# A change to a kernel

A Trainium2 kernel in Tile for eight cores. Each change is traced through the code before it is run; then its result is given, and at the end why.

## The inputs

From the reference program:

~~~python
D_MODEL = 1024
BATCH = 1
SEQ = 256
DEPTH = 1
MEM_LEN = 256
NORM_EPS = 1e-6
SSD_HEAD_DIM = 64
SSD_HEADS = D_MODEL // SSD_HEAD_DIM
SSD_INNER = SSD_HEADS * SSD_HEAD_DIM
SSD_GROUPS = 4
SSD_HEADS_PER_GROUP = SSD_HEADS // SSD_GROUPS
SSD_STATE = 128
SSD_CONV = 4
SSD_CHUNK = 128
SSD_CONV_CH = SSD_INNER + 2 * SSD_GROUPS * SSD_STATE
FOX_HEAD_DIM = 128
FOX_HEADS = D_MODEL // FOX_HEAD_DIM
FOX_INNER = FOX_HEADS * FOX_HEAD_DIM
Q_BLOCK = 128
N_BRANCH = 2
IN_SPLITS = (SSD_INNER, SSD_CONV_CH, SSD_HEADS, FOX_INNER, FOX_INNER, FOX_INNER, FOX_HEADS, N_BRANCH * D_MODEL)
IN_COLS = sum(IN_SPLITS)
X_HEADS = 4
X_HEAD_DIM = D_MODEL // X_HEADS
N_EXPERTS = 32
TOP_K = 4
D_EXPERT = D_MODEL
SWIGLU_ALPHA = 1.702
SWIGLU_LIMIT = 7.0
EXPERT_BLOCK = 128
kernel_name = 'hybrid_ssd_fox_moe_layer'
~~~

The reference program's inputs, by name, type and shape, before any split over the cores:

~~~text
x: bfloat16 [1, 256, 1024]
mem: bfloat16 [1, 256, 1024]
norm_mix_g: bfloat16 [1, 1024]
w_in: bfloat16 [1, 1024, 8216]
conv_w: bfloat16 [1, 4, 2048]
conv_b: bfloat16 [1, 2048]
dt_bias: bfloat16 [1, 16]
a_log: bfloat16 [1, 16]
d_skip: bfloat16 [1, 16]
ssd_norm_g: bfloat16 [1, 1024]
w_ssd_branch: bfloat16 [1, 1024, 1024]
b_forget: bfloat16 [1, 8]
w_fox_branch: bfloat16 [1, 1024, 1024]
b_gates: bfloat16 [1, 2, 1024]
w_out: bfloat16 [1, 1024, 1024]
norm_cross_g: bfloat16 [1, 1024]
norm_mem_g: bfloat16 [1, 1024]
w_cross_q: bfloat16 [1, 1024, 1024]
w_cross_kv: bfloat16 [1, 1024, 2048]
w_cross_o: bfloat16 [1, 1024, 1024]
norm_ffn_g: bfloat16 [1, 1024]
w_router: bfloat16 [1, 1024, 32]
b_router: bfloat16 [1, 32]
w_expert_in: bfloat16 [1, 32, 1024, 2048]
b_expert_in: bfloat16 [1, 32, 2048]
w_expert_out: bfloat16 [1, 32, 1024, 1024]
b_expert_out: bfloat16 [1, 32, 1024]
norm_final_g: bfloat16 [1024]
~~~

## The kernel

This version passes the check below. Parts that the changes do not touch are left out, as marked.

~~~python
import contextlib
from concourse import mybir
import concourse.bass as bass
from concourse.alu_op_type import AluOpType as A
AF = mybir.ActivationFunctionType
BF = mybir.dt.bfloat16
F16 = mybir.dt.float16
F32 = mybir.dt.float32
CORES = ("core_a", "core_b", "hbm")
G8 = [list(range(8))]
NEG = -1.0e30
EPS = 1e-6
def input_shard_spec():
    return {
        "w_ssd_branch": (None, None, CORES),
        "w_fox_branch": (None, None, CORES),
        "w_out": (None, None, CORES),
        "w_cross_q": (None, None, ("core_a", "core_b")),
        "w_cross_o": (None, None, CORES),
        "w_expert_in": (None, CORES, None, None),
        "b_expert_in": (None, CORES, None),
        "w_expert_out": (None, CORES, None, None),
# ... lines 23 to 30 left out
def kernel(tc, ins, outs):
# ... lines 32 to 34 left out
    pid = nc.partition_id()
    spid = pid
    uid = [0]
    def nm(p):
        uid[0] += 1
        return f"{p}{uid[0]}"
    bulk = []
    DEPTH = 4
    def after(a, b):
        tc.add_manual_dep(a.ins, b.ins.name, mybir.DependencyInfo(mybir.DependencyClass.Sync, mybir.DependencyReason.DATA), reason="bound the bulk loads in flight")
    def bulk_load(dst, src):
        d = sp.dma_start(out=dst, in_=src)
        if len(bulk) >= DEPTH:
            after(d, bulk[-DEPTH])
        bulk.append(d)
    RING = 14
    stack = contextlib.ExitStack()
    def gather_all(i, dst, src, pattern, sizes=None):
        inc = cc.remote_dma_broadcast_einops(dst, src, remote_sem=cc.sems[i], repeat=pattern, sizes=sizes)
        cc.wait_inc(cc.sems[i], inc, acquire=[dst])
    with (
        tc.sbuf_pool(name="cst", bufs=1) as cst,
        tc.sbuf_pool(name="wex", bufs=1) as wex,
# ... lines 58 to 60 left out
    ):
        def bank(cols, dt=F32):
            return pp.tile([128, cols], dt, tag="b", name=nm("ps"))
        TAGS = {
# ... lines 65 to 67 left out
            "mall": "S3", "fo": "S3",
            "uT": "S7", "xgT": "S7",
            "mem_sb": "S8", "wqT": "S8", "un": "S8",
            "pin": "S9", "mT": "S9", "part": "S9",
            "sendb": "S10", "mqk": "S10", "sq2": "S10",
            "usq0": "R1", "msq0": "R1", "sgf": "R1",
            "usq1": "R2", "msq1": "R2", "sqf": "R2",
            "diag": "D1", "hA": "D1",
            "raw": "D2", "PG": "D2",
            "xbc": "D3", "P1": "D3",
            "th": "D4", "sqh": "D4", "glt0": "D4",
# ... lines 79 to 83 left out
            "qk": "D12", "aT3": "D12",
            "tg": "D10", "ysb0": "D10",
            "mg": "D11", "ysb1": "D11",
            "yo": "D10",
        }
        def T(shape, dt, name):
            return sb.tile(shape, dt, name=name, tag=TAGS.get(name, name))
        def ring(shape):
            return wex.tile(shape, BF, tag="w", name=nm("w"), bufs=RING)
        wm = cst.tile([128, 512], BF, name="wm")
        dve.memset(wm[:], 0.0)
        x_sb = T([128, 2, 1024], BF, "x_sb")
        xv = ins["x"][0].rearrange("(t p) d -> p t d", p=128)
        sp.dma_start(out=x_sb[:, 0], in_=xv[:, 0])
        act.dma_start(out=x_sb[:, 1], in_=xv[:, 1])
        g8 = T([8, 128], BF, "g8")
        act.dma_start(out=g8[:], in_=ins["norm_mix_g"][0].rearrange("(k p) -> k p", p=128))
        w_in = ins["w_in"][0]
        def wseg(dst, col):
            bulk_load(dst, w_in[:, col].rearrange("(k p) c -> p k c", p=128))
        grp = spid // 2
        rA = ring([128, 4, 8, 128])
        w_bc, w_fs = rA[:, 0:2], rA[:, 2:4]
        cwr = T([15, 128], BF, "cwr")
        cb = T([1, 3, 128], BF, "cb")
        brow = T([1, 3], BF, "brow")
        prm = T([128, 4], BF, "prm")
        w_dtf = T([128, 8, 3], BF, "w_dtf")
        w_r = T([128, 8, 32], BF, "w_r")
        wseg(w_bc[:, 0], bass.ds(grp * 128 + 2048, 128))
        for i, off in enumerate((spid * 128, grp * 128 + 1024, grp * 128 + 1536)):
            sp.dma_start(out=cwr[i * 4 : i * 4 + 4], in_=ins["conv_w"][0, :, bass.ds(off, 128)])
        sp.dma_start(out=cwr[12:13], in_=ins["ssd_norm_g"][0:1, :])
        sp.dma_start(out=cwr[13:15], in_=ins["b_gates"][0])
        wseg(w_bc[:, 1], bass.ds(grp * 128 + 2560, 128))
        wseg(w_dtf[:, :, 0:2], bass.ds(spid * 2 + 3072, 2))
        wseg(w_dtf[:, :, 2:3], bass.ds(spid + 6160, 1))
        w_blk = [ring([128, 8, 512]) for _ in range(2)]
        blk = spid * 1024 + ((spid + 5) // 8) * 16 + ((spid + 2) // 8) * 8
        for h in range(2):
            for k in range(0, 8, 2):
                bulk_load(w_blk[h][:, k : k + 2], w_in[k * 128 : (k + 2) * 128, bass.ds(blk + h * 512, 512)].rearrange("(k p) c -> p k c", p=128))
        mem_sb = T([128, 2, 1024], BF, "mem_sb")
        bulk_load(mem_sb[:], ins["mem"][0].rearrange("(t p) d -> p t d", p=128))
        w_kv = ring([128, 8, 512])
        wkv = ins["w_cross_kv"][0].rearrange("(k p) c -> p k c", p=128)
        bulk_load(w_kv[:, :, 0:256], wkv[:, :, bass.ds(grp * 256, 256)])
        bulk_load(w_kv[:, :, 256:512], wkv[:, :, bass.ds(grp * 256 + 1024, 256)])
        bulk_load(w_fs[:, 0], ins["w_ssd_branch"][0].rearrange("(p k) c -> p k c", p=128))
        bulk_load(w_fs[:, 1], ins["w_fox_branch"][0].rearrange("(p k) c -> p k c", p=128))
        rE = ring([128, 4096])
        w_q = rE[:, 0:2048].rearrange("p (k c) -> p k c", k=8)
        w_out = rE[:, 2048:3072].rearrange("p (k c) -> p k c", k=8)
        w_o = rE[:, 3072:4096].rearrange("p (k c) -> p k c", k=8)
        bulk_load(w_out, ins["w_out"][0].rearrange("(p k) c -> p k c", p=128))
        xc = T([128, 2, 128], BF, "xc")
        bulk_load(w_q, ins["w_cross_q"][0].rearrange("(k p) c -> p k c", p=128))
        bulk_load(w_o.rearrange("p (h c) n -> p h c n", h=4), ins["w_cross_o"][0].rearrange("(h p c) n -> p h c n", h=4, c=2))
        bulk_load(w_r, ins["w_router"][0].rearrange("(k p) c -> p k c", p=128))
        b1t = T([128, 4, 128], BF, "b1t")
        dve.memset(b1t[:], 0.0)
        sp.dma_start(out=b1t[0:16], in_=ins["b_expert_in"][0].rearrange("e (c p) -> c e p", p=128))
        b2t = T([4, 1024], BF, "b2t")
        sp.dma_start(out=b2t[:], in_=ins["b_expert_out"][0])
        gfin = T([32, 1024], BF, "gfin")
        sp.dma_start(out=gfin[:], in_=ins["norm_final_g"][None, :].to_broadcast([32, 1024]))
        def const(shape, dt, name):
            return cst.tile(shape, dt, name=name)
        id16 = const([128, 128], F16, "id16")
        pool.memset(id16[:], 0.0)
        pool.affine_select(out=id16[:], in_=id16[:], compare_op=A.not_equal, fill=1.0, base=0, pattern=[[-1, 128]], channel_multiplier=1)
        mhalf = const([128, 2], F32, "mhalf")
        pool.memset(mhalf[:], -0.5)
        pool.dma_start(out=brow[:, 0:2], in_=ins["dt_bias"][0:1, :])
        pool.dma_start(out=brow[:, 2:3], in_=ins["b_forget"][0:1, :])
        for i, off in enumerate((spid * 128, grp * 128 + 1024, grp * 128 + 1536)):
            pool.dma_start(out=cb[:, i], in_=ins["conv_b"][0:1, bass.ds(off, 128)])
        eps4 = const([128, 1], F32, "eps4")
        pool.memset(eps4[:], 4 * EPS)
        idb = const([128, 128], BF, "idb")
        dve.tensor_copy(idb[:], id16[:])
        pw0 = bank(512)
        for _ in range(9):
            pe.matmul(pw0[:], lhsT=wm[:, 0:128], rhs=wm[:], start=True, stop=True)
        gcol = T([128, 32], F32, "gcol")
        pg8 = bank(8, BF)
        pe.transpose(pg8[:], g8[:], idb[0:8, 0:8])
        dve.tensor_copy(gcol[:, 0:8], pg8[:])
        def norm_transpose(src, gc, name, late=()):
            ss = T([128, 2], F32, name + "ss")
            dgx = T([128, 2, 128], F16, name + "dgx")
            dstT = T([128, 8, 256], F16, name + "T")
            sq0 = T([128, 1024], BF, name + "sq0")
            sq1 = T([128, 1024], BF, name + "sq1")
            s0 = act.activation(sq0[:], src[:, 0], AF.Square, accum_out=ss[:, 0:1])
            s1 = dve.scalar_tensor_tensor(out=sq1[:], in0=src[:, 1], scalar=1.0, in1=src[:, 1], op0=A.mult, op1=A.mult, accum_out=ss[:, 1:2])
            if late:
                after(s0, late[0])
                after(s1, late[1])
            dve.tensor_scalar(out=ss[:], in0=ss[:], scalar1=1.0 / 1024, scalar2=EPS, op0=A.mult, op1=A.add)
            pool.tensor_tensor(out=ss[:], in0=ss[:], in1=mhalf[:], op=A.pow)
            for t in range(2):
                dve.tensor_scalar(out=dgx[:, t], in0=id16[:], scalar1=ss[:, t : t + 1], scalar2=None, op0=A.mult)
            for h in range(2):
                for t in range(2):
                    pt = bank(512)
                    for k in range(4):
                        kk = h * 4 + k
                        pe.matmul(pt[:, k * 128 : (k + 1) * 128], lhsT=src[:, t, kk * 128 : (kk + 1) * 128], rhs=dgx[:, t], start=(k == 0), stop=(k == 3))
                    if h == 1 and t == 0:
                        for k in range(4):
                            act.activation(dstT[:, 4 + k, 0:128], pt[:, k * 128 : (k + 1) * 128], AF.Copy, scale=gcol[:, gc + 4 + k : gc + 5 + k])
                    else:
                        dve.tensor_tensor(
                            out=dstT[:, h * 4 : h * 4 + 4, t * 128 : (t + 1) * 128],
                            in0=pt[:].rearrange("p (k f) -> p k f", k=4),
                            in1=gcol[:, gc + h * 4 : gc + h * 4 + 4].unsqueeze(2).to_broadcast([128, 4, 128]),
                            op=A.mult,
                        )
            return dstT
        uT = norm_transpose(x_sb, 0, "u")
        pool.dma_start(out=prm[:, 0:2], in_=ins["a_log"][0:1, :].to_broadcast([128, 2]))
        pool.dma_start(out=prm[:, 2:4], in_=ins["d_skip"][0:1, :].to_broadcast([128, 2]))
        uone = const([128, 256], BF, "uone")
        pool.memset(uone[:], 1.0)
        pool.affine_select(out=uone[:, 0:128], in_=uone[:, 0:128], compare_op=A.is_ge, fill=0.0, base=0, pattern=[[1, 128]], channel_multiplier=-1)
        U, ONE = uone[:, 0:128], uone[:, 128:256]
        mge = const([128, 128], BF, "mge")
        pool.memset(mge[:], 0.0)
        pool.affine_select(out=mge[:], in_=mge[:], compare_op=A.is_ge, fill=NEG, base=0, pattern=[[1, 128]], channel_multiplier=-1)
        mle = const([128, 128], BF, "mle")
        pool.memset(mle[:], 0.0)
        pool.affine_select(out=mle[:], in_=mle[:], compare_op=A.is_ge, fill=NEG, base=0, pattern=[[-1, 128]], channel_multiplier=1)
        sgn = const([128, 2, 3], F32, "sgn")
        pool.memset(sgn[:, :, 0:2], 1.0)
        pool.memset(sgn[:, :, 2:3], -1.0)
        g24 = T([24, 128], BF, "g24")
        for i, n in enumerate(("norm_mem_g", "norm_cross_g", "norm_ffn_g")):
            pool.dma_start(out=g24[i * 8 : i * 8 + 8], in_=ins[n][0].rearrange("(k p) -> k p", p=128))
        b_r = T([128, 32], BF, "b_r")
        pool.dma_start(out=b_r[:], in_=ins["b_router"][0:1, :].to_broadcast([128, 32]))
        iot = const([128, 64], F16, "iot")
        pool.iota(iot[:], pattern=[[1, 64]], base=1, channel_multiplier=0, allow_small_or_imprecise_dtypes=True)
        fold = const([128, 2, 32], F16, "fold")
        pool.memset(fold[:], 0.0)
        f16 = const([128, 16], F32, "f16")
        dve.reduce_sum(out=f16[:], in_=id16[:].rearrange("p (r a) -> p a r", r=8), axis=mybir.AxisListType.X)
        for i in range(2):
            dve.tensor_copy(fold[:, i, 16 * i : 16 * i + 16], f16[:])
        gsel = const([128, 4, 32], BF, "gsel")
        pool.memset(gsel[:], 1.0 / 16)
        pool.affine_select(out=gsel[:], in_=gsel[:], compare_op=A.is_ge, fill=0.0, base=0, pattern=[[-32, 4], [0, 32]], channel_multiplier=1)
        pool.affine_select(out=gsel[:], in_=gsel[:], compare_op=A.is_ge, fill=0.0, base=31, pattern=[[32, 4], [0, 32]], channel_multiplier=-1)
        thr = const([128, 3], F32, "thr")
        for i in range(3):
            pool.memset(thr[:, i : i + 1], 64.5 * (i + 1))
        ind = const([128, 4, 2, 2, 64], BF, "ind")
        pool.memset(ind[:], 0.0)
        pool.affine_select(out=ind[:], in_=ind[:], compare_op=A.not_equal, fill=1.0, base=0, pattern=[[-2, 4], [-8, 2], [-1, 2], [0, 64]], channel_multiplier=1)
        sel2 = const([4, 4, 64], BF, "sel2")
        pool.memset(sel2[:], 0.0)
        pool.affine_select(out=sel2[:], in_=sel2[:], compare_op=A.not_equal, fill=1.0, base=0, pattern=[[-1, 4], [0, 64]], channel_multiplier=1)
        id8 = const([128, 128], F16, "id8")
        dve.tensor_scalar(out=id8[:], in0=id16[:], scalar1=0.125, scalar2=None, op0=A.mult)
        id2 = const([128, 128], BF, "id2")
        dve.tensor_scalar(out=id2[:], in0=id16[:], scalar1=2.0, scalar2=None, op0=A.mult)
        dve.tensor_copy(xc[:], x_sb[:, :, bass.ds(pid * 128, 128)])
        cwc = T([128, 15], F32, "cwc")
        pcw = bank(15, BF)
        pe.transpose(pcw[:], cwr[:], idb[0:15, 0:15])
        dve.tensor_copy(cwc[:, 0:13], pcw[:, 0:13])
        dve.tensor_scalar(out=cwc[:, 13:15], in0=pcw[:, 13:15], scalar1=0.5, scalar2=None, op0=A.mult)
        ssa = T([128, 2, 256], BF, "ssa")
        yall = T([128, 8, 256], F16, "yall")
        fall = T([128, 8, 256], F16, "fall")
        mall = T([128, 8, 256], F16, "mall")
        h1h = T([128, 8, 128], F16, "h1h")
        oall = T([128, 8, 256], F16, "oall")
        h2a = T([128, 8, 256], F16, "h2a")
        pin = T([128, 8, 256], F16, "pin")
        cc = stack.enter_context(tc.collective(replica_groups=G8, shared_outs=[ssa[:], yall[:], fall[:], mall[:], h1h[:], oall[:], h2a[:], pin[:]], sems=8))
        v_sb = T([128, 2, 128], F16, "v_sb")
        v3 = T([128, 2, 3], F32, "v3")
        pvd = bank(6)
        for t in range(2):
            o = pvd[:, t * 3 : t * 3 + 3]
            pe.matmul(o, lhsT=uone[0:1, 128:256], rhs=brow[:], start=True, stop=False)
            for k in range(8):
                pe.matmul(o, lhsT=uT[:, k, t * 128 : (t + 1) * 128], rhs=w_dtf[:, k], start=False, stop=(k == 7))
        dve.tensor_tensor(out=v3[:], in0=pvd[:].rearrange("p (t j) -> p t j", t=2), in1=sgn[:], op=A.mult)
        raw = T([128, 3, 259], F16, "raw")
        pool.memset(raw[:, :, 0:3], 0.0)
        xbc = T([128, 3, 256], F16, "xbc")
        for i in (1, 2):
            ps = bank(256)
            for k in range(8):
                pe.matmul(ps[:], lhsT=w_bc[:, i - 1, k], rhs=uT[:, k], start=(k == 0), stop=(k == 7))
            (dve.tensor_copy if i == 1 else act.copy)(raw[:, i, 3:259], ps[:])
        sendb = T([128, 8, 256], F16, "sendb")
        for d in range(8):
            ps = bank(256)
            for k in range(8):
                pe.matmul(ps[:], lhsT=w_blk[d // 4][:, k, (d % 4) * 128 : (d % 4 + 1) * 128], rhs=uT[:, k], start=(k == 0), stop=(k == 7))
            (act.copy if d % 2 else dve.tensor_copy)(sendb[:, d], ps[:])
        inc7 = cc.remote_dma_broadcast_einops(pin[:], sendb[:], remote_sem=cc.sems[7], rearrange="R p S f -> S p R f")
        cc.wait_inc(cc.sems[7], inc7, acquire=[pin[:]])
        coef = T([128, 2, 3], F32, "coef")
        dve.memset(coef[:], -1.0)
        ea = T([128, 2], F32, "ea")
        act.activation(ea[:], prm[:, 0:2], AF.Exp)
        for t in range(2):
            dve.tensor_scalar(out=coef[:, t, 0:2], in0=ea[:], scalar1=-1.0, scalar2=None, op0=A.mult)
        nab = T([128, 2, 3], F32, "nab")
        dve.scalar_tensor_tensor(out=nab[:], in0=v3[:], scalar=-1.0, in1=v3[:], op0=A.mult, op1=A.min)
        act.activation(nab[:], nab[:], AF.Exp)
        act.activation(nab[:], nab[:], AF.Ln, bias=1.0)
        dum = T([128, 2], F32, "dum")
        act.activation(dum[:], nab[:, 0, 0:2], AF.Exp)
        sp3 = T([128, 2, 3], F32, "sp3")
        dve.scalar_tensor_tensor(out=sp3[:], in0=v3[:], scalar=0.0, in1=nab[:], op0=A.max, op1=A.add)
        a3 = T([128, 2, 3], F32, "a3")
        dve.tensor_tensor(out=a3[:], in0=sp3[:], in1=coef[:], op=A.mult)
        ahl = T([128, 2, 2, 3], BF, "ahl")
        dve.tensor_copy(ahl[:, :, 0], a3[:])
        dve.tensor_tensor(out=ahl[:, :, 1], in0=a3[:], in1=ahl[:, :, 0], op=A.subtract)
        dt8 = T([128, 2, 2], F32, "dt8")
        dve.tensor_scalar(out=dt8[:], in0=sp3[:, :, 0:2], scalar1=0.125, scalar2=None, op0=A.mult)
# ... lines 311 to 313 left out
        dve.tensor_copy(nfh[:, :, 0], sf[:])
        dve.tensor_tensor(out=nfh[:, :, 1], in0=sf[:], in1=nfh[:, :, 0], op=A.subtract)
        diag = T([128, 3, 4, 128], BF, "diag")
        for i in range(3):
            for j in range(4):
                dve.tensor_scalar(out=diag[:, i, j], in0=idb[:], scalar1=cwc[:, i * 4 + j : i * 4 + j + 1], scalar2=None, op0=A.mult)
        did = T([128, 2, 128], BF, "did")
        dsk = T([128, 2], F32, "dsk")
        dve.tensor_scalar(out=dsk[:], in0=prm[:, 2:4], scalar1=0.5, scalar2=None, op0=A.mult)
        for h in range(2):
            dve.tensor_scalar(out=did[:, h], in0=idb[:], scalar1=dsk[:, h : h + 1], scalar2=None, op0=A.mult)
        th = T([128, 3, 256], F32, "th")
        def conv(i):
            pc = bank(256)
            pe.matmul(pc[:], lhsT=cb[:, i], rhs=uone[0:1, 128:256].unsqueeze(1).to_broadcast([1, 2, 128]), start=True, stop=False)
            for j in range(4):
                pe.matmul(pc[:], lhsT=diag[:, i, j], rhs=raw[:, i, j : j + 256], start=False, stop=(j == 3))
            act.activation(th[:, i], pc[:], AF.Tanh, scale=0.5)
            dve.scalar_tensor_tensor(out=xbc[:, i], in0=th[:, i], scalar=1.0, in1=pc[:], op0=A.add, op1=A.mult)
        conv(1)
# ... lines 334 to 343 left out
        pcb = bank(384)
        pe.matmul(pcb[:, 0:256], lhsT=xbc[:, 1, 0:128], rhs=xbc[:, 2], start=True, stop=True)
        pe.matmul(pcb[:, 256:384], lhsT=xbc[:, 1, 128:256], rhs=xbc[:, 2, 128:256], start=True, stop=True)
        def ab(t, i, j):
            return ahl[:, t, i, j : j + 1].to_broadcast([128, 128])
        Gm = T([128, 2, 384], F16, "Gm")
        Ld = T([128, 2, 384], F32, "Ld")
        for h in range(2):
            pd = bank(384)
            pe.matmul(pd[:, 0:256], lhsT=ab(0, 0, h), rhs=uone[:], start=True, stop=False)
            pe.matmul(pd[:, 0:256], lhsT=ab(0, 1, h), rhs=uone[:], start=False, stop=False)
            pe.matmul(pd[:, 128:256], lhsT=ab(1, 0, h), rhs=U, start=False, stop=False)
            pe.matmul(pd[:, 128:256], lhsT=ab(1, 1, h), rhs=U, start=False, stop=False)
            pe.matmul(pd[:, 0:128], lhsT=idb[:], rhs=mge[:], start=False, stop=True)
            pe.matmul(pd[:, 256:384], lhsT=ab(0, 0, h), rhs=ONE, start=True, stop=False)
            pe.matmul(pd[:, 256:384], lhsT=ab(0, 1, h), rhs=ONE, start=False, stop=False)
            pe.matmul(pd[:, 256:384], lhsT=ab(1, 0, h), rhs=U, start=False, stop=False)
            pe.matmul(pd[:, 256:384], lhsT=ab(1, 1, h), rhs=U, start=False, stop=False)
            pe.matmul(pd[:, 256:384], lhsT=idb[:], rhs=mge[:], start=False, stop=True)
            act.activation(Ld[:, h, 0:256], pd[:, 0:256], AF.Exp, bias=nacol[:, 0, h : h + 1])
            act.activation(Ld[:, h, 256:384], pd[:, 256:384], AF.Exp, bias=nacol[:, 1, h : h + 1])
            dve.scalar_tensor_tensor(out=Gm[:, h, 0:256], in0=Ld[:, h, 0:256], scalar=dt8[:, 0, h : h + 1], in1=pcb[:, 0:256], op0=A.mult, op1=A.mult)
            dve.scalar_tensor_tensor(out=Gm[:, h, 256:384], in0=Ld[:, h, 256:384], scalar=dt8[:, 1, h : h + 1], in1=pcb[:, 256:384], op0=A.mult, op1=A.mult)
        dve.tensor_copy(raw[:, 0, 3:259], pin[:, 1])
        conv(0)
        pf = T([128, 2, 256], F16, "pf")
        mx = T([128, 2], F32, "mx")
        sm = T([128, 2], F32, "sm")
        nf = lambda t, i: nfh[:, t, i : i + 1].to_broadcast([128, 128])
        for t in range(2):
            w = 128 * (t + 1)
            s = bank(256)
            pe.matmul(s[:, 0:w], lhsT=pin[:, 3, t * 128 : (t + 1) * 128], rhs=pin[:, 4, 0:w], start=True, stop=False)
            for i in range(2):
                pe.matmul(s[:, 0:w], lhsT=nf(0, i), rhs=uone[:, 0:w], start=False, stop=False)
            if t == 1:
                for i in range(2):
                    pe.matmul(s[:, 128:256], lhsT=nf(1, i), rhs=U, start=False, stop=False)
            pe.matmul(s[:, t * 128 : w], lhsT=idb[:], rhs=mle[:], start=False, stop=True)
            dve.reduce_max(out=mx[:, t : t + 1], in_=s[:, 0:w], axis=mybir.AxisListType.X)
            dve.tensor_scalar(out=mx[:, t : t + 1], in0=mx[:, t : t + 1], scalar1=-(128.0 ** -0.5), scalar2=None, op0=A.mult)
            act.activation(pf[:, t, 0:w], s[:, 0:w], AF.Exp, bias=mx[:, t : t + 1], scale=128.0 ** -0.5, accum_out=sm[:, t : t + 1])
            dve.reciprocal(sm[:, t : t + 1], sm[:, t : t + 1])
            dve.tensor_scalar(out=pf[:, t, 0:w], in0=pf[:, t, 0:w], scalar1=sm[:, t : t + 1], scalar2=None, op0=A.mult)
        pvt = bank(256, F16)
        for t in range(2):
            pe.transpose(pvt[:, t * 128 : (t + 1) * 128], pin[:, 5, t * 128 : (t + 1) * 128], id16[:])
        act.copy(v_sb[:], pvt[:].rearrange("p (t f) -> p t f", t=2))
        thz = T([128, 256], F32, "thz")
        zs = T([128, 256], F32, "zs")
        act.activation(thz[:], pin[:, 0], AF.Tanh, scale=0.5)
        dve.scalar_tensor_tensor(out=zs[:], in0=thz[:], scalar=1.0, in1=pin[:, 0], op0=A.add, op1=A.mult)
        xt_ps = bank(256, F16)
        for t in range(2):
            pe.transpose(xt_ps[:, t * 128 : (t + 1) * 128], xbc[:, 0, t * 128 : (t + 1) * 128], id16[:])
        xtok = T([128, 2, 128], F16, "xtok")
        act.copy(xtok[:], xt_ps[:].rearrange("p (t f) -> p t f", t=2))
        ptT = bank(384, F16)
        pT = T([128, 384], F16, "pT")
        po = bank(256)
        pe.transpose(ptT[:, 0:128], pf[:, 0, 0:128], id16[:])
        pe.transpose(ptT[:, 128:256], pf[:, 1, 0:128], id16[:])
        pe.transpose(ptT[:, 256:384], pf[:, 1, 128:256], id16[:])
        dve.tensor_copy(pT[:], ptT[:])
        pe.matmul(po[:], lhsT=v_sb[:, 0], rhs=pT[:, 0:256], start=True, stop=False)
        pe.matmul(po[:, 128:256], lhsT=v_sb[:, 1], rhs=pT[:, 256:384], start=False, stop=True)
        yf = T([128, 256], F16, "yf")
        dve.tensor_copy(yf[:], po[:])
        gather_all(2, fall[:], yf[:], "R (a b) f -> S (R a) b f", {"b": 8})
        py = [bank(256), bank(256)]
        for h in range(2):
            hs = slice(h * 64, h * 64 + 64)
            o = py[h]
            pe.matmul(o[hs, :], lhsT=xtok[:, 0, hs], rhs=Gm[:, h, 0:256], start=True, stop=False)
            pe.matmul(o[hs, 128:256], lhsT=xtok[:, 1, hs], rhs=Gm[:, h, 256:384], start=False, stop=False)
            pe.matmul(o[hs, 0:128], lhsT=xtok[:, 0, hs], rhs=did[:, h], start=False, stop=False)
            pe.matmul(o[hs, 128:256], lhsT=xtok[:, 1, hs], rhs=did[:, h], start=False, stop=True)
        gat = T([128, 256], F32, "gat")
        sqg = T([128, 256], BF, "sqg")
        for h in range(2):
            hs = slice(h * 64, h * 64 + 64)
            dve.tensor_tensor(out=gat[hs, :], in0=py[h][hs, :], in1=zs[hs, :], op=A.mult)
        sqg_i = act.activation(sqg[:], gat[:], AF.Square)
        yn = T([128, 256], F16, "yn")
        yn_i = dve.tensor_scalar(out=yn[:], in0=gat[:], scalar1=cwc[:, 12:13], scalar2=None, op0=A.mult)
        gather_all(1, yall[:], yn[:], "R (a b) f -> S (R a) b f", {"b": 8})
        pss = bank(256)
        pe.matmul(pss[0:16, :], lhsT=uone[:, 128:144], rhs=sqg[:], start=True, stop=True)
        ssl = T([16, 2, 256], BF, "ssl")
        dve.tensor_copy(ssl[:, 0], pss[0:16, :])
        dve.tensor_tensor(out=ssl[:, 1], in0=pss[0:16, :], in1=ssl[:, 0], op=A.subtract)
        gather_all(0, ssa[:], ssl[:], "R p t f -> S (R p) t f")
        tg = T([128, 2, 256], F32, "tg")
        for i in range(2):
            act.activation(tg[:, i], pin[:, 6 + i], AF.Tanh, scale=0.5, bias=cwc[:, 13 + i : 14 + i])
        act.activation(dum[:, 1:2], tg[:, 1, 0:1], AF.Sqrt, scale=0.0, bias=1.0)
        pg24 = bank(24, BF)
        pe.transpose(pg24[:], g24[:], idb[0:24, 0:24])
        dve.tensor_copy(gcol[:, 8:32], pg24[:])
        memT = norm_transpose(mem_sb, 8, "m", (sqg_i, yn_i))
        mg = T([128, 2, 256], F32, "mg")
        def branch(i, src):
            ps = bank(256)
            for k in range(8):
                pe.matmul(ps[:], lhsT=w_fs[:, i, k], rhs=src[:, k], start=(k == 0), stop=(k == 7))
            dve.scalar_tensor_tensor(out=mg[:, i], in0=tg[:, i], scalar=1.0, in1=ps[:], op0=A.add, op1=A.mult)
        pgr = bank(256)
        for i in range(2):
            pe.matmul(pgr[:], lhsT=gsel[:].rearrange("p j m -> p (j m)"), rhs=ssa[:, i], start=(i == 0), stop=(i == 1))
        ssg = T([128, 256], F32, "ssg")
        act.activation(ssg[:], pgr[:], AF.Sqrt, scale=1.0 / 256, bias=eps4[:])
        rsg = T([128, 256], F16, "rsg")
        with nc.allow_low_precision(reason="a scale of fp16 activations"):
            dve.reciprocal(rsg[:], ssg[:])
        act.activation(dum[:, 0:1], ssg[:, 0:1], AF.Exp, scale=0.0)
        for b in range(0, 8, 4):
            dve.tensor_tensor(out=yall[:, b : b + 4], in0=yall[:, b : b + 4], in1=rsg[:].unsqueeze(1).to_broadcast([128, 4, 256]), op=A.mult)
        kT = T([128, 2, 256], F16, "kT")
        vm = T([128, 2, 256], F16, "vm")
        for c in range(2):
            ps = bank(256)
            for k in range(8):
                pe.matmul(ps[:], lhsT=w_kv[:, k, c * 128 : (c + 1) * 128], rhs=memT[:, k], start=(k == 0), stop=(k == 7))
            act.copy(kT[:, c], ps[:])
        branch(1, fall)
        branch(0, yall)
# ... lines 470 to 472 left out
        for t in range(2):
            ps = bank(256)
            for k in range(8):
                pe.matmul(ps[:], lhsT=memT[:, k, t * 128 : (t + 1) * 128], rhs=w_kv[:, k, 256:512], start=(k == 0), stop=(k == 7))
            act.copy(vm[:, t].rearrange("p (c m) -> p c m", c=2), ps[:].rearrange("p (m c) -> p c m", c=2))
        wqT = T([128, 2, 1024], BF, "wqT")
        for c in range(2):
            ps = bank(1024, BF)
            for k in range(8):
                pe.transpose(ps[:, k * 128 : (k + 1) * 128], w_q[:, k, c * 128 : (c + 1) * 128], idb[:])
            (act.copy if c == 0 else dve.tensor_copy)(wqT[:, c], ps[:])
        ph = bank(256)
# ... lines 485 to 492 left out
        hA = T([128, 4, 2, 128], F16, "hA")
        dve.tensor_copy(hA[:], h1s[:].rearrange("p (h f) -> p h f", h=2).unsqueeze(1).to_broadcast([128, 4, 2, 128]))
        inc4 = cc.remote_dma_broadcast_einops(h1h[:], hA[:].rearrange("p a h f -> p (a h) f"), remote_sem=cc.sems[4], rearrange="R p S f -> S p R f")
        cc.wait_inc(cc.sems[4], inc4, acquire=[h1h[:]])
        mqk = T([128, 8, 256], F16, "mqk")
        for k in range(8):
            ps = bank(256)
            for c in range(2):
                m = pe.matmul(ps[:], lhsT=wqT[:, c, k * 128 : (k + 1) * 128], rhs=kT[:, c], start=(c == 0), stop=(c == 1))
                if k >= 2 and c == 0:
                    after(m, ph_i)
            if k % 2 == 0:
                dve.tensor_scalar(out=mqk[:, k], in0=ps[:], scalar1=gcol[:, 16 + k : 17 + k], scalar2=None, op0=A.mult)
            else:
                act.activation(mqk[:, k], ps[:], AF.Copy, scale=gcol[:, 16 + k : 17 + k])
        wrg = T([128, 8, 32], F16, "wrg")
        for k in range(8):
# ... lines 510 to 517 left out
        for k in range(8):
            pe.matmul(psq[:], lhsT=sqh[:, k], rhs=uone[:, 255:256], start=(k == 0), stop=(k == 7))
        rq = T([128, 1], F32, "rq")
        dve.tensor_scalar(out=rq[:], in0=psq[:], scalar1=0.25, scalar2=256 * EPS, op0=A.mult, op1=A.add)
# ... lines 522 to 525 left out
        pc_ = T([128, 256], F16, "pc_")
        act.activation(pc_[:], ps[:], AF.Exp, bias=mxc[:, 0:1], scale=rq[:], accum_out=mxc[:, 1:2])
        dve.reciprocal(mxc[:, 1:2], mxc[:, 1:2])
        dve.tensor_scalar(out=pc_[:], in0=pc_[:], scalar1=mxc[:, 1:2], scalar2=None, op0=A.mult)
        pct = bank(256, F16)
        for t in range(2):
            pe.transpose(pct[:, t * 128 : (t + 1) * 128], pc_[:, t * 128 : (t + 1) * 128], id16[:])
        pcT = T([128, 2, 128], F16, "pcT")
        dve.tensor_copy(pcT[:], pct[:].rearrange("p (t f) -> p t f", t=2))
# ... lines 535 to 542 left out
        for _ in range(11):
            pe.matmul(pwo[:], lhsT=id16[:], rhs=oT[:], start=True, stop=True)
        ph2 = bank(256)
        n = 0
# ... lines 547 to 553 left out
        stack.close()
        w1d = ins["w_expert_in"][0]
        w2d = ins["w_expert_out"][0]
        order = []
        for q in range(2):
            order += [(1, e, j) for e in (2 * q, 2 * q + 1) for j in range(4)]
            order += [(2, e, d) for d in range(2) for e in (2 * q, 2 * q + 1)]
        chunks = {}
        def chunk(key):
            if key not in chunks:
                kind, e, j = key
                if kind == 1:
                    w = ring([128, 8, 2, 256])
                    src = w1d[e].rearrange("(k p) (h x c) -> p k h x c", p=128, h=2, x=4)[:, :, :, j]
                    for h in range(2):
                        for k in range(0, 8, 4):
                            bulk_load(w[:, k : k + 4, h], src[:, k : k + 4, h])
                    chunks[key] = w
                else:
# ... lines 573 to 576 left out
                    for c in range(0, 512, cn):
                        for k in range(0, 8, kn):
                            for p in pair:
                                bulk_load(chunks[p][:, k : k + kn, c : c + cn], w2d[p[1], k * 128 : (k + kn) * 128, j * 512 + c : j * 512 + c + cn].rearrange("(k p) d -> p k d", p=128))
            return chunks[key]
        for key in order[:RING]:
# ... lines 583 to 594 left out
        for t in range(2):
            for k in range(8):
                pe.matmul(ps2[:, t : t + 1], lhsT=sq2[:, k, t * 128 : (t + 1) * 128], rhs=uone[:, 255:256], start=(k == 0), stop=(k == 7))
        def onehot(at, engs):
            for t in range(2):
                dve.tensor_tensor(out=P1[:, t], in0=iot[:].unsqueeze(1).to_broadcast([128, 4, 64]), in1=at[:, t].unsqueeze(2).to_broadcast([128, 4, 64]), op=A.is_equal)
            for t in range(2):
                engs[1].tensor_tensor(out=PG[:, t], in0=P1[:, t], in1=gt4[:, t].unsqueeze(2).to_broadcast([128, 4, 64]), op=A.mult)
# ... lines 603 to 637 left out
        for _ in range(7):
# ... lines 639 to 642 left out
        PG = T([128, 2, 4, 64], F16, "PG")
# ... lines 644 to 657 left out
        opos = T([128, 2, 4], F32, "opos")
        def up(e):
            for jj in range(2):
                ps = bank(512)
# ... lines 662 to 679 left out
        PIECES = [(0, 512), (512, 256), (768, 256)]
        def down(q, c0, w, ks, engs):
            if (q, c0) not in yps:
                yps[q, c0] = [bank(w // len(engs)) for _ in engs]
# ... lines 684 to 693 left out
            if 7 in ks:
                for x, y in enumerate(yps[q, c0]):
                    o = c0 + x * n
                    (act.copy if engs[x] is act else dve.tensor_copy)(ysbs[q][:, o : o + n], y[:])
        def scatter(q, p):
            c0, w = PIECES[p]
            for t in range(2):
                pe.matmul(po_[p][t][:], lhsT=PGT[:, q, t * 128 : (t + 1) * 128], rhs=ysbs[q][:, c0 : c0 + w], start=False, stop=(q == 1))
        def piece(tile, p):
            c0, w = PIECES[p]
            return tile[:, 2 * c0 : 2 * (c0 + w)].rearrange("p (t f) -> p t f", t=2)
# ... lines 705 to 722 left out
        PGT = T([128, 2, 256], F16, "PGT")
        act.copy(PGT[:], pgt[:].rearrange("p (q f) -> p q f", q=2))
        po_ = {}
        def prefill(p):
            c0, w = PIECES[p]
            po_[p] = [bank(w) for _ in range(2)]
            for t in range(2):
                for c in range(0, w, 128):
                    pe.matmul(po_[p][t][:, c : c + 128], lhsT=h2a[:, (c0 + c) // 128, t * 128 : (t + 1) * 128], rhs=id8[:], start=(c == 0), stop=False)
# ... lines 732 to 740 left out
        part = T([128, 2048], F16, "part")
        def last(p):
            c0, w = PIECES[p]
            if p == 0:
# ... lines 745 to 762 left out
        sgf = T([32, 1024], F16, "sgf")
        def finish(store, produce):
            with tc.collective(replica_groups=G8, shared_outs=[rec[:], fo[:]], sems=5) as cc:
                incs = []
# ... lines 767 to 845 left out
~~~

## The check

Each version is built for the chip and then run in the instruction-level simulator with its race detector on. The run must end, and the outputs must be finite and agree with the reference within bounds. A version can fail by a data race, a semaphore race, a deadlock, NaN or inf, wrong values, a read of memory that it has not written, or a refusal by the build. The simulator fills memory that was never written with NaN and refuses most reads of bytes that still belong to an earlier tile. Tile gives a tile its slot at its first write; tiles of one tag take their slots in the order in which the code first writes them, while other ready work may be reordered; a deadlock over slots is found when the kernel is built.

## Change 1, to the kernel above

~~~diff
--- before.py
+++ after.py
@@ -111,24 +111,27 @@
         w_dtf = T([128, 8, 3], BF, "w_dtf")
         w_r = T([128, 8, 32], BF, "w_r")
         wseg(w_bc[:, 0], bass.ds(grp * 128 + 2048, 128))
+        wseg(w_bc[:, 1], bass.ds(grp * 128 + 2560, 128))
+        wseg(w_dtf[:, :, 0:2], bass.ds(spid * 2 + 3072, 2))
+        wseg(w_dtf[:, :, 2:3], bass.ds(spid + 6160, 1))
         for i, off in enumerate((spid * 128, grp * 128 + 1024, grp * 128 + 1536)):
             sp.dma_start(out=cwr[i * 4 : i * 4 + 4], in_=ins["conv_w"][0, :, bass.ds(off, 128)])
         sp.dma_start(out=cwr[12:13], in_=ins["ssd_norm_g"][0:1, :])
         sp.dma_start(out=cwr[13:15], in_=ins["b_gates"][0])
-        wseg(w_bc[:, 1], bass.ds(grp * 128 + 2560, 128))
-        wseg(w_dtf[:, :, 0:2], bass.ds(spid * 2 + 3072, 2))
-        wseg(w_dtf[:, :, 2:3], bass.ds(spid + 6160, 1))
         w_blk = [ring([128, 8, 512]) for _ in range(2)]
         blk = spid * 1024 + ((spid + 5) // 8) * 16 + ((spid + 2) // 8) * 8
         for h in range(2):
             for k in range(0, 8, 2):
                 bulk_load(w_blk[h][:, k : k + 2], w_in[k * 128 : (k + 2) * 128, bass.ds(blk + h * 512, 512)].rearrange("(k p) c -> p k c", p=128))
         mem_sb = T([128, 2, 1024], BF, "mem_sb")
-        bulk_load(mem_sb[:], ins["mem"][0].rearrange("(t p) d -> p t d", p=128))
+        memv = ins["mem"][0].rearrange("(t p) d -> p t d", p=128)
+        for t in range(2):
+            bulk_load(mem_sb[:, t], memv[:, t])
         w_kv = ring([128, 8, 512])
         wkv = ins["w_cross_kv"][0].rearrange("(k p) c -> p k c", p=128)
-        bulk_load(w_kv[:, :, 0:256], wkv[:, :, bass.ds(grp * 256, 256)])
-        bulk_load(w_kv[:, :, 256:512], wkv[:, :, bass.ds(grp * 256 + 1024, 256)])
+        for i in range(2):
+            for k in (0, 4):
+                bulk_load(w_kv[:, k : k + 4, i * 256 : i * 256 + 256], wkv[:, k : k + 4, bass.ds(grp * 256 + i * 1024, 256)])
         bulk_load(w_fs[:, 0], ins["w_ssd_branch"][0].rearrange("(p k) c -> p k c", p=128))
         bulk_load(w_fs[:, 1], ins["w_fox_branch"][0].rearrange("(p k) c -> p k c", p=128))
         rE = ring([128, 4096])
@@ -137,7 +140,9 @@
         w_o = rE[:, 3072:4096].rearrange("p (k c) -> p k c", k=8)
         bulk_load(w_out, ins["w_out"][0].rearrange("(p k) c -> p k c", p=128))
         xc = T([128, 2, 128], BF, "xc")
-        bulk_load(w_q, ins["w_cross_q"][0].rearrange("(k p) c -> p k c", p=128))
+        wqv = ins["w_cross_q"][0].rearrange("(k p) c -> p k c", p=128)
+        for k in (0, 4):
+            bulk_load(w_q[:, k : k + 4], wqv[:, k : k + 4])
         bulk_load(w_o.rearrange("p (h c) n -> p h c n", h=4), ins["w_cross_o"][0].rearrange("(h p c) n -> p h c n", h=4, c=2))
         bulk_load(w_r, ins["w_router"][0].rearrange("(k p) c -> p k c", p=128))
         b1t = T([128, 4, 128], BF, "b1t")
@@ -163,11 +168,16 @@
         idb = const([128, 128], BF, "idb")
         dve.tensor_copy(idb[:], id16[:])
         pw0 = bank(512)
-        for _ in range(9):
-            pe.matmul(pw0[:], lhsT=wm[:, 0:128], rhs=wm[:], start=True, stop=True)
+        def busy(n, first=None):
+            for _ in range(n):
+                m = pe.matmul(pw0[:], lhsT=wm[:, 0:128], rhs=wm[:], start=True, stop=True)
+                if first is not None:
+                    after(m, first)
+        busy(12)
         gcol = T([128, 32], F32, "gcol")
         pg8 = bank(8, BF)
-        pe.transpose(pg8[:], g8[:], idb[0:8, 0:8])
+        pg8_i = pe.transpose(pg8[:], g8[:], idb[0:8, 0:8])
+        busy(3, pg8_i)
         dve.tensor_copy(gcol[:, 0:8], pg8[:])
         def norm_transpose(src, gc, name, late=()):
             ss = T([128, 2], F32, name + "ss")
@@ -189,7 +199,7 @@
                     pt = bank(512)
                     for k in range(4):
                         kk = h * 4 + k
-                        pe.matmul(pt[:, k * 128 : (k + 1) * 128], lhsT=src[:, t, kk * 128 : (kk + 1) * 128], rhs=dgx[:, t], start=(k == 0), stop=(k == 3))
+                        fin[0] = pe.matmul(pt[:, k * 128 : (k + 1) * 128], lhsT=src[:, t, kk * 128 : (kk + 1) * 128], rhs=dgx[:, t], start=(k == 0), stop=(k == 3))
                     if h == 1 and t == 0:
                         for k in range(4):
                             act.activation(dstT[:, 4 + k, 0:128], pt[:, k * 128 : (k + 1) * 128], AF.Copy, scale=gcol[:, gc + 4 + k : gc + 5 + k])
@@ -201,7 +211,9 @@
                             op=A.mult,
                         )
             return dstT
+        fin = [None]
         uT = norm_transpose(x_sb, 0, "u")
+        busy(4, fin[0])
         pool.dma_start(out=prm[:, 0:2], in_=ins["a_log"][0:1, :].to_broadcast([128, 2]))
         pool.dma_start(out=prm[:, 2:4], in_=ins["d_skip"][0:1, :].to_broadcast([128, 2]))
         uone = const([128, 256], BF, "uone")
@@ -250,7 +262,7 @@
         dve.tensor_copy(xc[:], x_sb[:, :, bass.ds(pid * 128, 128)])
         cwc = T([128, 15], F32, "cwc")
         pcw = bank(15, BF)
-        pe.transpose(pcw[:], cwr[:], idb[0:15, 0:15])
+        pcw_i = pe.transpose(pcw[:], cwr[:], idb[0:15, 0:15])
         dve.tensor_copy(cwc[:, 0:13], pcw[:, 0:13])
         dve.tensor_scalar(out=cwc[:, 13:15], in0=pcw[:, 13:15], scalar1=0.5, scalar2=None, op0=A.mult)
         ssa = T([128, 2, 256], BF, "ssa")
@@ -264,13 +276,6 @@
         cc = stack.enter_context(tc.collective(replica_groups=G8, shared_outs=[ssa[:], yall[:], fall[:], mall[:], h1h[:], oall[:], h2a[:], pin[:]], sems=8))
         v_sb = T([128, 2, 128], F16, "v_sb")
         v3 = T([128, 2, 3], F32, "v3")
-        pvd = bank(6)
-        for t in range(2):
-            o = pvd[:, t * 3 : t * 3 + 3]
-            pe.matmul(o, lhsT=uone[0:1, 128:256], rhs=brow[:], start=True, stop=False)
-            for k in range(8):
-                pe.matmul(o, lhsT=uT[:, k, t * 128 : (t + 1) * 128], rhs=w_dtf[:, k], start=False, stop=(k == 7))
-        dve.tensor_tensor(out=v3[:], in0=pvd[:].rearrange("p (t j) -> p t j", t=2), in1=sgn[:], op=A.mult)
         raw = T([128, 3, 259], F16, "raw")
         pool.memset(raw[:, :, 0:3], 0.0)
         xbc = T([128, 3, 256], F16, "xbc")
@@ -279,6 +284,13 @@
             for k in range(8):
                 pe.matmul(ps[:], lhsT=w_bc[:, i - 1, k], rhs=uT[:, k], start=(k == 0), stop=(k == 7))
             (dve.tensor_copy if i == 1 else act.copy)(raw[:, i, 3:259], ps[:])
+        pvd = bank(6)
+        for t in range(2):
+            o = pvd[:, t * 3 : t * 3 + 3]
+            pe.matmul(o, lhsT=uone[0:1, 128:256], rhs=brow[:], start=True, stop=False)
+            for k in range(8):
+                pe.matmul(o, lhsT=uT[:, k, t * 128 : (t + 1) * 128], rhs=w_dtf[:, k], start=False, stop=(k == 7))
+        dve.tensor_tensor(out=v3[:], in0=pvd[:].rearrange("p (t j) -> p t j", t=2), in1=sgn[:], op=A.mult)
         sendb = T([128, 8, 256], F16, "sendb")
         for d in range(8):
             ps = bank(256)
@@ -364,7 +376,7 @@
             act.activation(Ld[:, h, 256:384], pd[:, 256:384], AF.Exp, bias=nacol[:, 1, h : h + 1])
             dve.scalar_tensor_tensor(out=Gm[:, h, 0:256], in0=Ld[:, h, 0:256], scalar=dt8[:, 0, h : h + 1], in1=pcb[:, 0:256], op0=A.mult, op1=A.mult)
             dve.scalar_tensor_tensor(out=Gm[:, h, 256:384], in0=Ld[:, h, 256:384], scalar=dt8[:, 1, h : h + 1], in1=pcb[:, 256:384], op0=A.mult, op1=A.mult)
-        dve.tensor_copy(raw[:, 0, 3:259], pin[:, 1])
+        pool.tensor_copy(raw[:, 0, 3:259], pin[:, 1])
         conv(0)
         pf = T([128, 2, 256], F16, "pf")
         mx = T([128, 2], F32, "mx")
@@ -431,30 +443,37 @@
         pe.matmul(pss[0:16, :], lhsT=uone[:, 128:144], rhs=sqg[:], start=True, stop=True)
         ssl = T([16, 2, 256], BF, "ssl")
         dve.tensor_copy(ssl[:, 0], pss[0:16, :])
-        dve.tensor_tensor(out=ssl[:, 1], in0=pss[0:16, :], in1=ssl[:, 0], op=A.subtract)
+        ssl_i = dve.tensor_tensor(out=ssl[:, 1], in0=pss[0:16, :], in1=ssl[:, 0], op=A.subtract)
         gather_all(0, ssa[:], ssl[:], "R p t f -> S (R p) t f")
         tg = T([128, 2, 256], F32, "tg")
         for i in range(2):
             act.activation(tg[:, i], pin[:, 6 + i], AF.Tanh, scale=0.5, bias=cwc[:, 13 + i : 14 + i])
-        act.activation(dum[:, 1:2], tg[:, 1, 0:1], AF.Sqrt, scale=0.0, bias=1.0)
+        after(act.activation(dum[:, 1:2], tg[:, 1, 0:1], AF.Sqrt, scale=0.0, bias=1.0), sqg_i)
         pg24 = bank(24, BF)
         pe.transpose(pg24[:], g24[:], idb[0:24, 0:24])
         dve.tensor_copy(gcol[:, 8:32], pg24[:])
-        memT = norm_transpose(mem_sb, 8, "m", (sqg_i, yn_i))
+        memT = norm_transpose(mem_sb, 8, "m", (sqg_i, ssl_i))
         mg = T([128, 2, 256], F32, "mg")
         def branch(i, src):
             ps = bank(256)
             for k in range(8):
                 pe.matmul(ps[:], lhsT=w_fs[:, i, k], rhs=src[:, k], start=(k == 0), stop=(k == 7))
             dve.scalar_tensor_tensor(out=mg[:, i], in0=tg[:, i], scalar=1.0, in1=ps[:], op0=A.add, op1=A.mult)
-        pgr = bank(256)
-        for i in range(2):
-            pe.matmul(pgr[:], lhsT=gsel[:].rearrange("p j m -> p (j m)"), rhs=ssa[:, i], start=(i == 0), stop=(i == 1))
-        ssg = T([128, 256], F32, "ssg")
+        pgr = bank(8)
+        for t in range(2):
+            for i in range(2):
+                pe.matmul(pgr[:, t * 4 : t * 4 + 4], lhsT=ssa[:, i, t * 128 : (t + 1) * 128], rhs=gsel[:, :, 0], start=(i == 0), stop=(i == 1))
+        ssg = T([128, 8], F32, "ssg")
         act.activation(ssg[:], pgr[:], AF.Sqrt, scale=1.0 / 256, bias=eps4[:])
+        rs8 = T([128, 8], F32, "rs8")
+        dve.reciprocal(rs8[:], ssg[:])
+        rsx = T([128, 8, 32], F16, "rsx")
+        dve.tensor_copy(rsx[:], rs8[:].unsqueeze(2).to_broadcast([128, 8, 32]))
+        prs = bank(256)
+        for t in range(2):
+            pe.matmul(prs[:, t * 128 : (t + 1) * 128], lhsT=rsx[:, t * 4 : t * 4 + 4].rearrange("p g r -> p (g r)"), rhs=id16[:], start=True, stop=True)
         rsg = T([128, 256], F16, "rsg")
-        with nc.allow_low_precision(reason="a scale of fp16 activations"):
-            dve.reciprocal(rsg[:], ssg[:])
+        dve.tensor_copy(rsg[:], prs[:])
         act.activation(dum[:, 0:1], ssg[:, 0:1], AF.Exp, scale=0.0)
         for b in range(0, 8, 4):
             dve.tensor_tensor(out=yall[:, b : b + 4], in0=yall[:, b : b + 4], in1=rsg[:].unsqueeze(1).to_broadcast([128, 4, 256]), op=A.mult)
~~~

### Trace

1. Diff inventory, in order.
 - `w_bc[:, 1]` and both `w_dtf` loads move ahead of the `cwr` loads.
 - `mem_sb`, `w_kv` and `w_q` are loaded in more, smaller pieces.
 - `pw0` is written by a helper `busy`: 12, then 3, then 4 matmuls, the last two with `after`.
 - `norm_transpose` stores its last matmul in `fin[0]`; `pcw_i` is named.
 - The `pvd` block moves behind the `raw` 1 and 2 projections.
 - `raw[:, 0, 3:259]` is copied by `pool` instead of `dve`.
 - The `Sqrt` into `dum` gains `after(..., sqg_i)`; the late pair of `memT` becomes `(sqg_i, ssl_i)`.
 - `pgr` becomes [128, 8], `ssg` [128, 8]; `rs8`, `rsx` and bank `prs` are new; `rsg` is copied from `prs`.

2. Load pieces: is every byte still written? `mem_sb[:, t]` for t = 0, 1 covers both [128, 1024] halves, with source `memv[:, t]` of the same shape. For `w_kv`, (i, k) = (0,0), (0,4), (1,0), (1,4) writes rows k to k+3 and columns i*256 to i*256+255, which tiles 8 by 512 exactly. The source start `grp * 256 + i * 1024` gives the old two offsets. `w_q[:, 0:4]` and `w_q[:, 4:8]` cover 8 by 256, which is columns 0:2048 of `rE`. Nothing is missed.

3. Can the chain in `bulk_load` close a cycle? `after(d, bulk[-DEPTH])` ties each load to the fourth earlier one, and `bulk` grows in code order, so every edge points backward. `w_bc` and `w_dtf` keep their relative order. The five ring tiles here (`rA`, two `w_blk`, `w_kv`, `rE`) fit in `RING = 14`, so none waits for a slot.

4. Does `pw0`, now held longer, starve the bank tag? It lives from `busy(12)` to `busy(4, fin[0])`. Tiles first written in between are `pg8` and four `pt`, so at most six are live, against eight PSUM banks. The pool's `bufs` is in left-out lines. Even with fewer, `pg8` frees at the `gcol` copy and each `pt` at its DVE or ACT evacuation. Those need `gcol`, `ss` and `dgx`, none of which waits for the final `busy`.

5. Direction of the new edges: `after(m, first)` calls `add_manual_dep(a.ins, b.ins.name, ...)`, the form used for a load that waits on an earlier load, so `m` is ordered after `first`. `pg8_i` precedes `busy(3, ...)`, and `fin[0]` after the call is the k = 3 matmul of h = 1, t = 1, also earlier. No backward wait arises. `fin = [None]` stands after the `def` but before the first call, so the closure finds it; the second call only overwrites it. `pw0` is never read; each of its matmuls has `start=True` and `wm` is memset, so no NaN can spread from it.

6. Moved `pvd`: who needs `v3` early? The projections of `raw` 1 and 2 use only `w_bc` and `uT`. The first reader of `v3` is the `nab` instruction, after `sendb`. `brow`, `w_dtf`, `sgn` and `uone` are written above. In the bank, t = 0 runs start through k = 7, then t = 1 starts in columns 3:6. The Trainium skill's PSUM page says `first_mm` clears bits and not data, so the finished first group survives.

7. `pool.tensor_copy(raw[:, 0, 3:259], pin[:, 1])`: may GpSimd do it? Both operands are fp16 in SBUF; `raw` starts at byte 6 of its row, a multiple of 2. No PSUM is touched. The two sides are [128, 256]. The copy and the earlier `raw[:, :, 0:3]` memset hit disjoint columns.

8. Could that copy read `pin` before arrival, or block its own queue? `cc.wait_inc(cc.sems[7], inc7, acquire=[pin[:]])` precedes it and makes `pin` an acquired tile, which Tile tracks for any engine. The send of `sendb` takes its data only from projections, and this copy is traced after it, so no core's send of `sendb` needs this copy. `conv(0)` then waits on `raw` through a tracked dependency. Its later users feed gathers 1 and 0, which come later still. `mT` and `part` share slot S9 with `pin`, and the release counts the pool reader too.

9. The ordering hunks: `sqg_i` comes before the `Sqrt` on the same engine, and `ssl_i` is on DVE before `s1`. `ssl_i` depends on `pss`, hence on `sqg_i`, and on nothing from `memT`. Dropping the edge to `yn_i` removes an explicit dependency, not a data one: `s1` reads `mem_sb` and writes `msq1`, while `yn` is sent by a gather with its own tracking.

10. New `pgr` by hand. For t = 0, i = 0: lhsT `ssa[:, 0, 0:128]` is [128, 128], rhs `gsel[:, :, 0]` is [128, 4] with step 32, and the output is [128, 4] at columns 0:4. i = 1 adds the low part. t = 1 starts on columns 4:8 after group 0 has ended, so clearing its bits costs nothing. Both operands are bf16. All eight columns are written before the activation reads them.

11. Is the group sum the same? `gsel[p, j, m]` is 1/16 for p in 32j..32j+31 whatever m, so column 0 is representative. Old row j*32+m held group j's sum for token f; now partition f holds it in column t*4+j. `ssg`, `rs8` and `rsx` are elementwise; `rsx[tok, t*4+g, r]` repeats over 32 values of r.

12. Transposing back: lhsT `rsx[:, t*4 : t*4+4]` flattens contiguously to [128, 128] with index g*32+r, rhs is `id16`, both fp16. `prs[g*32+r, t*128+tok]` equals the value for group g. `yall` is laid out by `(R a)`, so partition p belongs to core p//16 and group p//32, which matches. The two `start=True` groups use disjoint columns and each is one matmul. `rsg` is [128, 256] fp16 as before.

13. Numeric range and dtype rules: `bias=eps4` keeps `ssg` at or above 0.002, so reciprocals stay at or below 500 and fit fp16. `reciprocal` now writes F32, so dropping `allow_low_precision` exposes nothing there; the fp16 casts are plain copies, as with `dve.tensor_copy(yf[:], po[:])`. The `Exp` into `dum` reads `ssg[:, 0:1]`, still present.

14. Space: `rs8` adds 32 bytes and `rsx` 512 per partition, while `ssg` shrinks from 1024 to 32; whether `ssg` shares a tag is left out. The one new bank, `prs`, comes after `pgr`, which frees at the `Sqrt` read, and `prs` itself frees at the `rsg` copy. No wait there depends on a later bank.

15. Weighing: no fault was followed to a failure. The riskiest new access is the `pool` read of `pin`, closed by `cc.wait_inc(..., acquire=[pin[:]])`; next is the regrouped scale, closed by p//32 matching g*32+r. The remaining doubt is the unseen bank count and tag map. The forecast is that the version passes.

Verdict before the run: it passes the check (chance of passing: 88 in 100).

### Result

The version passed the check.

## Why change 1 passed

A near version was refused by the build:

~~~text
AssertionError: matmul: the stationary operand (lhsT) lowers to [[8, 128], [1, 4], [0, 32]], which must be a [K, M] pattern with exactly one free dimension (got 3 dims including the partition dim); slice or rearrange lhsT so its free dims merge (the compiler back end: "RHS AP can only have one free dimension")
~~~

From that version to this one:

~~~diff
--- before.py
+++ after.py
@@ -466,10 +466,11 @@
         ssg = T([128, 8], F32, "ssg")
         act.activation(ssg[:], pgr[:], AF.Sqrt, scale=1.0 / 256, bias=eps4[:])
-        rs8 = T([128, 8], F16, "rs8")
-        with nc.allow_low_precision(reason="a scale of fp16 activations"):
-            dve.reciprocal(rs8[:], ssg[:])
+        rs8 = T([128, 8], F32, "rs8")
+        dve.reciprocal(rs8[:], ssg[:])
+        rsx = T([128, 8, 32], F16, "rsx")
+        dve.tensor_copy(rsx[:], rs8[:].unsqueeze(2).to_broadcast([128, 8, 32]))
         prs = bank(256)
         for t in range(2):
-            pe.matmul(prs[:, t * 128 : (t + 1) * 128], lhsT=rs8[:, t * 4 : t * 4 + 4].unsqueeze(2).to_broadcast([128, 4, 32]), rhs=id16[:], start=True, stop=True)
+            pe.matmul(prs[:, t * 128 : (t + 1) * 128], lhsT=rsx[:, t * 4 : t * 4 + 4].rearrange("p g r -> p (g r)"), rhs=id16[:], start=True, stop=True)
         rsg = T([128, 256], F16, "rsg")
         dve.tensor_copy(rsg[:], prs[:])
~~~

The easiest place to break was the new route from eight per-token scales back to 128 partitions. The second matmul needs each group's scale repeated over 32 columns of its stationary operand. This version materialises the repeat with `dve.tensor_copy(rsx[:], rs8[:].unsqueeze(2).to_broadcast([128, 8, 32]))`. It then passes `rsx[:, t * 4 : t * 4 + 4].rearrange("p g r -> p (g r)")`, whose steps 32 and 1 merge into one free dimension of 128.

The near version gave the matmul the broadcast itself, `rs8[:, t * 4 : t * 4 + 4].unsqueeze(2).to_broadcast([128, 4, 32])`. That lowers to `[[8, 128], [1, 4], [0, 32]]`: step 1 over 4 and step 0 over 32 cannot merge, so the build refused it. The deciding rule, one free dimension for lhsT, comes from the message.

The values hold too: row g*32+r of `prs` carries group g, and `yall`, gathered by `(R a)`, has partition p in group p//32. `rhs=gsel[:, :, 0]`, with step 32 over 4, is a single free dimension. The Pool copy of `pin[:, 1]` is ordered by `acquire=[pin[:]]`, which binds this core's later reads.

On a chip. No chip run of this version is shown, and a pass in the simulator leaves that open.

The trace in hindsight. The forecast was right. Steps 10 to 12 decided it; step 12 names the deciding fact, "flattens contiguously to [128, 128]", though not the rule that makes the flattening necessary. 

Recounted: 4 groups of 32 give 128 columns; with `eps4` at 4e-6, `ssg` is at least 0.002 and its reciprocal at most 500; `w_kv` is covered by four pieces of 4 rows by 256 columns; at most six banks are live under `pw0`.

Steps 4 and 14 rested on the left-out bank count and tag map. The pass settles both for the build: the slots sufficed and no cycle was found. It also settles the direction of the new edges as harmless.

To carry over. When a change feeds a broadcast or sliced tile to a matmul as lhsT, lower its free dimensions by hand and check that they merge into one; a step-0 repeat beside another free dimension does not, and can be copied out first, as here.
